# A change to a kernel

A Trainium2 kernel in Tile. Each change is traced through the code before it is run; then its result is given, and at the end why.

## The inputs

From the reference program:

~~~python
D_MODEL = 1024
BATCH = 1
SEQ = 1024
DEPTH = 2
GRID_W = 64
CTX_LEN = 256
N_MIXERS = 2
RET_HEADS = 4
RET_QK_DIM = D_MODEL // RET_HEADS
RET_V_DIM = 2 * D_MODEL // RET_HEADS
RET_CHUNK = 128
DECAY_EXP_FWD = 5.0
DECAY_EXP_BWD = 5.5
ROPE_BASE = 10000.0
CONV_WIDTH = 3
FFN_HIDDEN = -(-8 * D_MODEL // (3 * 256)) * 256
N_RET_LAYERS = (DEPTH + N_MIXERS - 1) // N_MIXERS
N_CONV_LAYERS = DEPTH // N_MIXERS
EPS = 1e-6
kernel_name = "hybrid_retention_shortconv_dit"
_drawn_inputs = setup_inputs
def setup_inputs(seed: int = 0) -> dict:
    key = jax.random.key(seed)
    ks = jax.random.split(key, 20)
    D, F = D_MODEL, FFN_HIDDEN
    nrm = jax.random.normal
    f32 = jnp.float32
    return {
        "x": nrm(ks[0], (BATCH, SEQ, D), f32),
        "c": nrm(ks[1], (BATCH, D), f32),
        "ctx": nrm(ks[2], (BATCH, CTX_LEN, D), f32),
        "c_ctx": nrm(ks[3], (D,), f32),
        "ada_w": nrm(ks[4], (DEPTH, D, 6 * D), f32) * (0.5 * D ** -0.5),
        "ada_b": nrm(ks[5], (DEPTH, 6 * D), f32) * 0.02,
        "norm_mix": 1.0 + 0.02 * nrm(ks[6], (DEPTH, D), f32),
        "norm_ffn": 1.0 + 0.02 * nrm(ks[7], (DEPTH, D), f32),
        "ret_w_qkvg": nrm(ks[8], (N_RET_LAYERS, D, 6 * D), f32) * D ** -0.5,
        "ret_w_o": nrm(ks[9], (N_RET_LAYERS, 2 * D, D), f32) * (2 * D) ** -0.5,
        "conv_w_in": nrm(ks[10], (N_CONV_LAYERS, D, 3 * D), f32) * D ** -0.5,
        "conv_w": nrm(ks[11], (N_CONV_LAYERS, CONV_WIDTH, D), f32) * CONV_WIDTH ** -0.5,
        "conv_w_out": nrm(ks[12], (N_CONV_LAYERS, D, D), f32) * D ** -0.5,
        "ffn_w1": nrm(ks[13], (DEPTH, D, F), f32) * D ** -0.5,
        "ffn_w3": nrm(ks[14], (DEPTH, D, F), f32) * D ** -0.5,
        "ffn_w2": nrm(ks[15], (DEPTH, F, D), f32) * F ** -0.5,
        "final_norm": 1.0 + 0.02 * nrm(ks[16], (D,), f32),
    }
def setup_inputs(seed=0):
    import zlib
    import numpy as np
    out = dict(_drawn_inputs(seed))
    spreads = {}
    factors = {'norm_mix': 3.885, 'norm_ffn': 6.457, 'final_norm': 2.85}
    for name, (base, spread) in spreads.items():
        noise = np.random.default_rng([zlib.crc32(name.encode()), seed]).standard_normal(out[name].shape)
        drawn = base * np.exp(spread * noise) if base else spread * noise
        out[name] = __import__('jax').numpy.asarray(drawn.astype(out[name].dtype))
    for name, factor in factors.items():
        out[name] = (out[name] * factor).astype(out[name].dtype)
    return out
~~~

## The kernel

This version passes the check below.

~~~python
from collections import deque
from contextlib import ExitStack
import numpy as np
import concourse.bass as bass
import concourse.tile as tile
from concourse import mybir
from concourse._compat import with_exitstack
from concourse.masks import make_identity
F32 = mybir.dt.float32
F32R = mybir.dt.float32r
I32 = mybir.dt.int32
AF = mybir.ActivationFunctionType
ALU = mybir.AluOpType
P = 128
D = 1024
T = 1024
CTX = 256
TB = 512
NTB = T // TB
KT = D // P
HEADS = 4
DK = 256
DV = 512
NCH = T // P
NCX = CTX // P
FH = 2816
FT = FH // P
EPS = 1e-6
R_O = ((0, 6), (6, 6), (12, 4))
R_F = ((0, 6), (6, 6), (12, 6), (18, 4))
R_C = ((0, 4), (4, 4))
C_ADAB = 0
C_NMIX = 96
C_NFFN = 112
C_FIN = 128
C_CONV = 136
N_COLS = 160
N_UNITS = 38
N_EXTRA = 6
N_TILES = 13
W_AHEAD = 8
E_GROUP = 3
@with_exitstack
def hybrid_kernel(ctx: ExitStack, tc: tile.TileContext, a: dict):
    nc = tc.nc
    const = ctx.enter_context(tc.tile_pool(name="const", bufs=1))
    up = ctx.enter_context(tc.tile_pool(name="up", bufs=N_UNITS))
    tp = ctx.enter_context(tc.tile_pool(name="tp", bufs=N_TILES))
    sm = ctx.enter_context(tc.tile_pool(name="sm", bufs=4))
    dr = ctx.enter_context(tc.tile_pool(name="dr", bufs=1, space=bass.MemoryType.DRAM))
    pp = ctx.enter_context(
        tc.tile_pool(name="pp", bufs=8, space=bass.MemoryType.PSUM, reuse_waits="tile")
    )
    def unit():
        return up.tile([P, 2, 512], F32R, tag="u", name="u")
    def raw():
        return up.tile([P, 1024], F32, tag="u", name="raw")
    def ttile():
        return tp.tile([P, 512], F32, tag="t", name="tt")
    first_phase = ExitStack()
    extra = {"e": first_phase.enter_context(tc.tile_pool(name="ep", bufs=N_EXTRA))}
    def raw2():
        return extra["e"].tile([P, 1024], F32, tag="e", name="raw2")
    def next_phase():
        first_phase.close()
        extra["l"] = ctx.enter_context(tc.tile_pool(name="lp", bufs=2 * N_EXTRA))
    def ttile2():
        return extra["l"].tile([P, 512], F32, tag="l", name="t2")
    def bank():
        return pp.tile([P, 512], F32, tag="p", name="ps")
    cols = const.tile([P, N_COLS], F32, name="cols")
    nc.sync.dma_start(cols, a["cols"])
    cc = const.tile([P, KT, 2], F32, name="cc")
    nc.sync.dma_start(cc, a["cc"])
    sc = const.tile([P, KT, 2], F32, name="sc")
    nc.scalar.activation(sc, cc, AF.Silu)
    ident = const.tile([P, P], F32, name="ident")
    make_identity(nc, ident)
    ones = const.tile([P, P], F32, name="ones")
    nc.vector.memset(ones, 1.0)
    hooks = deque()
    def nothing():
        pass
    def unit_done(n=1):
        for _ in range(n):
            if hooks:
                work = hooks.popleft()
                work()
                if work is nothing:
                    return
    def flush():
        while hooks:
            hooks.popleft()()
    def split(dst_hi, dst_lo, src, eng=None):
        nc.scalar.copy(dst_hi, src)
        (eng or nc.vector).tensor_sub(dst_lo, src, dst_hi.bitcast(F32))
    def mm3(ps, w_hi, w_lo, x_hi, x_lo, first, last, group=True):
        kw = {} if group else {"skip_group_check": True}
        nc.tensor.matmul(ps, w_hi, x_lo, start=first, stop=False, **kw)
        nc.tensor.matmul(ps, w_lo, x_hi, start=False, stop=False, **kw)
        nc.tensor.matmul(ps, w_hi, x_hi, start=False, stop=last, **kw)
    def rsqrt(dst, v, n):
        s = sm.tile([P, 8], I32, tag="rs_i", name="rs_i")
        nc.vector.tensor_scalar(
            s[:, :n], v.bitcast(I32), 1, None, op0=ALU.logical_shift_right
        )
        nc.vector.tensor_scalar(
            dst.bitcast(I32), s[:, :n], -1, 1597463007, op0=ALU.mult, op1=ALU.add
        )
        for _ in range(3):
            u = sm.tile([P, 8], F32, tag="rs_u", name="rs_u")
            nc.vector.tensor_tensor(u[:, :n], dst, dst, op=ALU.mult)
            nc.vector.scalar_tensor_tensor(
                u[:, :n], u[:, :n], -0.5, v, op0=ALU.mult, op1=ALU.mult
            )
            nc.vector.scalar_tensor_tensor(
                dst, u[:, :n], 1.5, dst, op0=ALU.add, op1=ALU.mult
            )
    def to_scale(s, gain):
        nc.vector.scalar_tensor_tensor(s, s, 1.0, gain, op0=ALU.add, op1=ALU.mult)
    def ada_raw(i, b):
        out = []
        for half in range(2):
            r = raw()
            nc.sync.dma_start(r, a["ada_w"][i, b, :, half * 1024 : (half + 1) * 1024])
            out += [r[:, k * 256 : (k + 1) * 256] for k in range(4)]
        return out
    mods = {
        (i, n): const.tile([P, KT], F32, name=f"ada_{i}_{n}")
        for i, n in ((0, 2), (0, 4), (0, 3), (0, 5), (1, 1), (1, 0), (1, 2), (1, 4), (1, 3), (1, 5))
    }
    gains = {(0, 4): C_NFFN, (1, 1): C_NMIX + 8, (1, 4): C_NFFN + 8}
    todo = deque((i, n, b) for i, n in mods for b in range(4))
    def ada_next():
        if not todo:
            return
        i, n, b = todo.popleft()
        r = ada_raw(i, n * 4 + b)
        box = []
        def rows(k0, k1):
            if k0 == 0:
                box.append(ttile()[:, :256])
                nc.vector.tensor_scalar(box[0], r[0], sc[:, 0, 0:1], None, op0=ALU.mult)
            for kt in range(max(k0, 1), k1):
                nc.vector.scalar_tensor_tensor(
                    box[0], r[kt], sc[:, kt, 0:1], box[0], op0=ALU.mult, op1=ALU.add
                )
        def over_partitions():
            ps = bank()
            for j in range(2):
                nc.tensor.matmul(
                    ps[:, j : j + 1], box[0][:, j * P : (j + 1) * P], ones[:, 0:1],
                    start=True, stop=True,
                )
            o = C_ADAB + i * 48 + n * 8 + b * 2
            out = mods[i, n][:, b * 2 : b * 2 + 2]
            nc.vector.tensor_tensor(out, ps[:, :2], cols[:, o : o + 2], op=ALU.add)
            if (i, n) in gains:
                to_scale(out, cols[:, gains[i, n] + b * 2 : gains[i, n] + b * 2 + 2])
        hooks.extend(lambda k=k: rows(k, k + 2) for k in range(0, KT, 2))
        hooks.extend([nothing, over_partitions])
    def until(ready):
        while not ready():
            hooks.popleft()()
    def urgent(work):
        hooks.extendleft(reversed(work))
    def ada_both(i, chunk, mid=nothing):
        cps = bank()
        for half in range(2):
            ps = bank()
            for e in range(2):
                r = ada_raw(i, chunk * 4 + half * 2 + e)
                for kt in range(KT):
                    nc.tensor.matmul(
                        ps[:2, e * 256 : (e + 1) * 256], sc[:, kt], r[kt],
                        start=kt == 0, stop=kt == KT - 1,
                    )
            row = ttile()
            nc.scalar.copy(row[:2], ps[:2])
            if half == 0:
                mid()
            for n in range(4):
                c = half * 4 + n
                nc.tensor.transpose(
                    cps[:, 2 * c : 2 * c + 2], row[:2, n * P : (n + 1) * P], ident[:2, :2]
                )
        out = const.tile([P, KT, 2], F32, name=f"adab_{i}_{chunk}")
        o = C_ADAB + i * 48 + chunk * 8
        nc.vector.tensor_tensor(
            out, cps[:, : 2 * KT].rearrange("p (k v) -> p k v", v=2),
            cols[:, o : o + 8].unsqueeze(2).to_broadcast([P, KT, 2]), op=ALU.add,
        )
        return out
    def sq_add(acc, h, first, n=512, eng=nc.vector):
        if first:
            nc.scalar.activation(acc[:, :n], h, AF.Square)
        else:
            s = ttile()
            nc.scalar.activation(s[:, :n], h, AF.Square)
            eng.tensor_tensor(acc[:, :n], acc[:, :n], s[:, :n], op=ALU.add)
    def rstd_diag(acc, n):
        nb = n // P
        ps = bank()
        for j in range(nb):
            nc.tensor.matmul(
                ps[:, j : j + 1], acc[:, j * P : (j + 1) * P], ones[:, 0:1],
                start=True, stop=True,
            )
        v = sm.tile([P, 8], F32, tag="rs_v", name="rs_v")
        nc.vector.tensor_scalar(
            v[:, :nb], ps[:, :nb], 1.0 / D, EPS, op0=ALU.mult, op1=ALU.add
        )
        y = sm.tile([P, 8], F32, tag="rs_y", name="rs_y")
        rsqrt(y[:, :nb], v[:, :nb], nb)
        dg = ttile()
        for j in range(nb):
            nc.vector.tensor_scalar(
                dg[:, j * P : (j + 1) * P], ident, y[:, j : j + 1], None, op0=ALU.mult
            )
        return dg
    def spread(dg, n):
        rb = bank()
        nc.tensor.matmul(rb[:, :n], ones, dg[:, :n], start=True, stop=True)
        return rb
    def modulated(dst_hi, dst_lo, h, s, sh, rb, n, eng=None):
        nc.vector.scalar_tensor_tensor(
            h, h, s, rb[:, :n], op0=ALU.mult, op1=ALU.mult
        )
        if eng is None:
            nc.scalar.activation(dst_hi, h, AF.Identity, bias=sh)
            nc.vector.scalar_tensor_tensor(
                dst_lo, h, sh, dst_hi.bitcast(F32), op0=ALU.add, op1=ALU.subtract
            )
        else:
            nc.scalar.activation(h, h, AF.Identity, bias=sh)
            split(dst_hi, dst_lo, h, eng)
    def load_raw(src, nk, alloc=raw):
        out = []
        for j in range(2):
            r = alloc()
            nc.sync.dma_start(r[:, : nk * P], src[:, j * nk * P : (j + 1) * nk * P])
            out.append(r)
        return out
    def pair_steps(out, src, nk):
        raws = []
        room = [None, 4]
        def part(j, kt, n):
            if room[1] == 4:
                room[:] = unit(), 0
            u, used = room
            s = slice(used * P, (used + n) * P)
            split(u[:, 0, s], u[:, 1, s], raws[j][:, kt * P : (kt + n) * P])
            for k in range(n):
                c = slice((used + k) * P, (used + k + 1) * P)
                out[kt + k, j] = (u[:, 0, c], u[:, 1, c])
            room[1] += n
        steps = [lambda: raws.extend(load_raw(src, nk))]
        used = 4
        for j in range(2):
            kt = 0
            while kt < nk:
                used %= 4
                n = min(4 - used, nk - kt)
                steps.append(lambda j=j, kt=kt, n=n: part(j, kt, n))
                used += n
                kt += n
        return steps
    def load_pair(src, nk):
        out = {}
        for step in pair_steps(out, src, nk):
            step()
        return out
    def grouped(steps, n):
        def run(i):
            for step in steps[i : i + n]:
                step()
        return [lambda i=i: run(i) for i in range(0, len(steps), n)]
    def product(xs, w, nk, tb, j):
        ps = bank()
        for kt in range(nk):
            x = xs[kt, tb]
            mm3(ps, *w[kt, j], x[:, 0], x[:, 1], kt == 0, kt == nk - 1)
        return ps
    def linear(xs, nk, blocks, tokens_first=False, between=None, pops=1):
        def one(w, tb, consume):
            until(lambda: len(w) == 2 * nk and all((kt, tb) in xs for kt in range(nk)))
            for j in range(2):
                consume(j, tb, product(xs, w, nk, tb, j), False)
                unit_done(pops)
        ws = {}
        def weights(n):
            if n < len(blocks) and n not in ws:
                src = blocks[n][0]
                ws[n] = src if isinstance(src, dict) else load_pair(src, nk)
        weights(0)
        if tokens_first:
            for tb in range(NTB):
                for n, (_, consume, *_) in enumerate(blocks):
                    weights(n + 1)
                    one(ws[n], tb, consume)
                if between is not None:
                    between(tb)
        else:
            for n, (_, consume, *_) in enumerate(blocks):
                weights(n + 1)
                for tb in range(NTB):
                    one(ws[n], tb, consume)
    def dram_steps(xs, src, k0, n):
        keys = [(k, tb) for tb in range(NTB) for k in range(n)]
        raws = {}
        def step(i):
            if i < len(keys):
                k, tb = keys[i]
                raws[i] = ttile()
                nc.sync.dma_start(raws[i], src(k0 + k, tb))
            if i >= 2:
                xs[keys[i - 2]] = in_parts(raws.pop(i - 2))
        return [lambda i=i: step(i) for i in range(len(keys) + 2)]
    def from_dram(xs, src, k0, n):
        for step in dram_steps(xs, src, k0, n):
            step()
    def in_parts(src):
        u = unit()
        split(u[:, 0], u[:, 1], src)
        return u
    S_X = {4: "21-11", 5: "22", 2: "11", 3: "12-22", 1: "11+22", 6: "11+12", 7: "21+22"}
    S_W = {4: "22", 5: "11+12", 2: "21+22", 3: "11", 1: "11+22", 6: "21-11", 7: "12-22"}
    S_ORDER = (4, 5, 2, 3, 1, 6, 7)
    S_AHEAD = 4
    def combined(parts, name, eng):
        if len(name) == 2:
            return parts[name]
        t = ttile()
        op = ALU.add if name[2] == "+" else ALU.subtract
        eng.tensor_tensor(t, parts[name[:2]], parts[name[3:]], op=op)
        return t
    def s_operand(xs, b, n, kt):
        name = S_X[n]
        parts = {f"{i + 1}{j + 1}": (kt + 4 * i, j) for i in range(2) for j in range(2)}
        if name in parts and parts[name] in xs:
            return xs[parts[name]]
        t = combined(
            {k: b[v] for k, v in parts.items()}, name, nc.gpsimd if kt % 2 else nc.vector
        )
        u = unit()
        split(u[:, 0], u[:, 1], t)
        return u
    def strassen(xc, blocks, tail, alloc=raw):
        seq = [(p, n) for p in range(len(blocks)) for n in S_ORDER]
        raws, ws = {}, {}
        def load(p):
            if p < len(blocks) and p not in raws:
                r = load_raw(blocks[p][0], KT, alloc)
                raws[p] = {
                    f"{j + 1}{i + 1}": r[j][:, i * 512 : (i + 1) * 512]
                    for i in range(2) for j in range(2)
                }
        def weight(i):
            if i < len(seq):
                p, n = seq[i]
                t = combined(raws[p], S_W[n], nc.vector)
                u = unit()
                split(u[:, 0], u[:, 1], t)
                ws[i] = u
        ahead = [lambda: load(0)] + [lambda i=i: weight(i) for i in range(S_AHEAD)]
        return ahead, lambda: strassen_products(xc, blocks, tail, seq, ws, load, weight)
    def strassen_products(xc, blocks, tail, seq, ws, load, weight):
        banks, m = {}, {}
        for i, (p, n) in enumerate(seq):
            consume = blocks[p][1]
            if n == S_ORDER[0]:
                load(p + 1)
                blocks[p][2]()
            if i == len(seq) - tail[0]:
                tail[1]()
            until(lambda: i in ws and len(xc[n]) == 4)
            weight(i + S_AHEAD)
            first = {4: "v", 5: "z", 1: "x", 6: "y"}.get(n)
            where = first or {2: "v", 3: "z", 7: "x"}[n]
            if first:
                banks[where] = bank()
            ps, w = banks[where], ws.pop(i)
            for kt in range(4):
                c = slice(kt * P, (kt + 1) * P)
                x = xc[n][kt]
                mm3(
                    ps, w[:, 0, c], w[:, 1, c], x[:, 0], x[:, 1],
                    first is not None and kt == 0, kt == 3, False,
                )
            if n in (4, 5, 1):
                m[n] = ttile()
                nc.scalar.copy(m[n], ps)
            if n == 2:
                consume(1, 0, ps, False)
            if n == 3:
                consume(0, 1, ps, False)
                nc.vector.tensor_sub(m[4], m[4], m[5])
                nc.vector.tensor_add(m[5], m[4], ps)
                nc.vector.tensor_sub(m[5], m[5], banks["v"])
            if n == 1:
                nc.vector.tensor_add(m[5], m[5], m[1])
            if n == 6:
                nc.vector.tensor_add(m[5], m[5], ps)
                consume(1, 1, m[5], True)
            if n == 7:
                nc.vector.tensor_add(m[4], m[4], ps)
                consume(0, 0, m[4], True)
            unit_done()
    def spilled(name, *counts, shape=(P, 512)):
        if not counts:
            return dr.tile(list(shape), F32, name=name)
        return [spilled(f"{name}_{i}", *counts[1:], shape=shape) for i in range(counts[0])]
    q_d = spilled("q_d", HEADS, 2, NTB)
    k_d = spilled("k_d", HEADS, (NCH + NCX) // 2)
    v_d = spilled("v_d", HEADS, NCH + NCX)
    g_d = spilled("g_d", HEADS, NCH)
    s_d = spilled("s_d", HEADS, NTB)
    og_d = spilled("og_d", HEADS, NTB, shape=(P, 4, 512))
    u_d = spilled("u_d", FT, NTB)
    h_d = spilled("h_d", KT, NTB)
    def piece(src):
        out = []
        for e in range(2):
            r = raw2()
            nc.sync.dma_start(r, src[:, e * 1024 : (e + 1) * 1024])
            out += [r[:, :512], r[:, 512:]]
        return out
    ct = [ttile() for _ in range(KT // 2)]
    for t, src in zip(ct, a["cxT"]):
        nc.scalar.dma_start(t, src)
    ch = [ct[kt // 2][:, (kt % 2) * CTX : (kt % 2 + 1) * CTX] for kt in range(KT)]
    acc = ttile()
    for kt, h in enumerate(ch):
        sq_add(acc, h, kt == 0, CTX)
    box = {}
    s1 = ada_both(0, 1, lambda: box.update(dg=rstd_diag(acc, CTX)))
    to_scale(s1, cols[:, C_NMIX : C_NMIX + 8].unsqueeze(2).to_broadcast([P, KT, 2]))
    ctx_blocks = [a["w_kc"][0, j] for j in range(2)]
    ctx_blocks += [a["w_v"][h // 2, h % 2] for h in range(HEADS)]
    c_raws, c_ws = {}, {}
    def ctx_load(n):
        if n < 2 * len(ctx_blocks):
            c_raws[n] = piece(ctx_blocks[n // 2][n % 2])
    def ctx_weight(b, kt):
        if b < len(ctx_blocks):
            c_ws[b, kt] = in_parts(c_raws[2 * b + kt // 4][kt % 4])
    def middle():
        rb = spread(box["dg"], CTX)
        for kt, h in enumerate(ch):
            nc.vector.scalar_tensor_tensor(
                h, h, s1[:, kt, 1:2], rb[:, :CTX], op0=ALU.mult, op1=ALU.mult
            )
        ctx_load(0)
        ctx_load(1)
        for kt in range(4):
            ctx_weight(0, kt)
    sh1 = ada_both(0, 0, middle)
    ac = {}
    for kt, h in enumerate(ch):
        if kt % 2 == 0:
            x = unit()
        ac[kt] = x[:, :, (kt % 2) * CTX : (kt % 2 + 1) * CTX]
        sh = sh1[:, kt, 1:2]
        nc.scalar.activation(ac[kt][:, 0], h, AF.Identity, bias=sh)
        nc.vector.scalar_tensor_tensor(
            ac[kt][:, 1], h, sh, ac[kt][:, 0].bitcast(F32), op0=ALU.add, op1=ALU.subtract
        )
    xr = [raw() for _ in range(KT)]
    xt = {(kt, tb): xr[kt][:, tb * TB : (tb + 1) * TB] for kt in range(KT) for tb in range(NTB)}
    xc = {n: {} for n in S_ORDER}
    def load_x(tb):
        for kt in range(KT):
            nc.sync.dma_start(xt[kt, tb], a["xT"][kt, tb])
    def x_hooks(tb):
        box = {}
        def sq(k2):
            if k2 == 0:
                box["acc"] = ttile()
            for kt in (2 * k2, 2 * k2 + 1):
                sq_add(box["acc"], xt[kt, tb], kt == 0, TB, nc.gpsimd)
        def diag():
            box["dg"] = rstd_diag(box["acc"], TB)
        def mod(k2):
            if k2 == 0:
                box["rb"] = spread(box["dg"], TB)
            for kt in (2 * k2, 2 * k2 + 1):
                h = xt[kt, tb]
                nc.vector.scalar_tensor_tensor(
                    h, h, s1[:, kt, 0:1], box["rb"], op0=ALU.mult, op1=ALU.mult
                )
                nc.scalar.activation(h, h, AF.Identity, bias=sh1[:, kt, 0:1])
        return (
            [lambda k2=k2: sq(k2) for k2 in range(4)],
            [nothing, diag, nothing, nothing] + [lambda k2=k2: mod(k2) for k2 in range(4)],
        )
    def x_operand(n, kt):
        xc[n][kt] = s_operand({}, xt, n, kt)
    def operand_hooks(n):
        return [lambda kt=kt: x_operand(n, kt) for kt in range(4)]
    kdec = const.tile([P, HEADS, NCH + NCX, 2], F32, name="kdec")
    nc.scalar.dma_start(kdec, a["kdec"])
    odec = const.tile([P, HEADS, 2], F32, name="odec")
    nc.scalar.dma_start(odec, a["odec"])
    lg = [
        [float(np.float32(np.log1p(-np.exp2(-e - h)))) for e in (5.0, 5.5)]
        for h in range(HEADS)
    ]
    steps = NCX + NCH
    vs, qh, kh, sh, st, s_hl, part, loaded, gates = {}, {}, {}, {}, {}, {}, {}, {}, {}
    ss = [sm.tile([P, NCH], F32, name=f"ss{h}", bufs=1) for h in range(HEADS)]
    ys = [sm.tile([P, NCH], F32, name=f"ys{h}", bufs=1) for h in range(HEADS)]
    def chunk(n, d):
        return NCH + n if n < NCX else (n - NCX if d == 0 else NCH + NCX - 1 - n)
    def get(key, src):
        if key not in loaded:
            t = ttile2() if key[0] == "v" else ttile()
            nc.sync.dma_start(t, src)
            loaded[key] = t
    def load_update(h, n, d):
        c = chunk(n, d)
        get(("k", h, c // 2, d), k_d[h][c // 2])
        get(("v", h, c), v_d[h][c])
    def load_read(h, n, d):
        c = chunk(n, d)
        for m in range(2):
            get(("q", h, c // 4, m), q_d[h][m][c // 4])
        if d == 0:
            get(("s", h, c // 4), s_d[h][c // 4])
            get(("v", h, c), v_d[h][c])
    def value(h, c):
        if (h, c) not in vs:
            v = loaded["v", h, c]
            t = unit()
            nc.scalar.copy(t[:, 0], v)
            nc.gpsimd.tensor_sub(t[:, 1], v, t[:, 0].bitcast(F32))
            vs[h, c] = t
    def prepare_update(h, n, d):
        c = chunk(n, d)
        k = loaded["k", h, c // 2, d][:, (c % 2) * DK : (c % 2 + 1) * DK]
        kd = kdec[:, h, c, d : d + 1]
        t = tp.tile([P, 2, DK], F32R, tag="t", name="kh")
        nc.scalar.activation(t[:, 0], k, AF.Copy, scale=kd)
        nc.vector.scalar_tensor_tensor(
            t[:, 1], k, kd, t[:, 0].bitcast(F32), op0=ALU.mult, op1=ALU.subtract
        )
        kh[h, n, d] = t
        value(h, c)
    def prepare_read(h, n, d):
        if d == 0:
            value(h, chunk(n, d))
    def prepare_queries(h, n, d):
        c = chunk(n, d)
        if (h, c // 4) not in qh:
            qh[h, c // 4] = []
            for m in range(2):
                t = unit()
                split(t[:, 0], t[:, 1], loaded["q", h, c // 4, m])
                qh[h, c // 4].append(t)
        if d == 0 and (h, c // 4) not in sh:
            t = unit()
            split(t[:, 0], t[:, 1], loaded["s", h, c // 4])
            sh[h, c // 4] = t
    def update(h, n, d):
        c = chunk(n, d)
        if n == 0:
            st[d] = [bank(), bank()]
        v, k = vs[h, c], kh[h, n, d]
        for m in range(2):
            mm3(
                st[d][m], k[:, 0, m * P : (m + 1) * P], k[:, 1, m * P : (m + 1) * P],
                v[:, 0], v[:, 1], n == 0, True, n == 0,
            )
        if n >= NCX - 1:
            f = float(np.exp((n - NCX + 1) * P * lg[h][d]))
            s_hl[d] = []
            for m in range(2):
                s = unit()
                nc.scalar.activation(s[:, 0], st[d][m], AF.Copy, scale=f)
                nc.vector.scalar_tensor_tensor(
                    s[:, 1], st[d][m], f, s[:, 0].bitcast(F32),
                    op0=ALU.mult, op1=ALU.subtract,
                )
                s_hl[d].append(s)
    def read(h, n, d):
        c = chunk(n, d)
        q = qh[h, c // 4]
        t0 = slice((c % 4) * P, (c % 4 + 1) * P)
        ops = bank()
        for m in range(2):
            mm3(
                ops, q[m][:, 0, t0], q[m][:, 1, t0],
                s_hl[d][m][:, 0], s_hl[d][m][:, 1], m == 0, m == 1 and d == 1,
            )
        if d == 0:
            v, s = vs[h, c], sh[h, c // 4]
            mm3(ops, s[:, 0, t0], s[:, 1, t0], v[:, 0], v[:, 1], False, True)
        od = odec[:, h, d : d + 1]
        if (h, c) not in part:
            ob = ttile2()
            nc.scalar.activation(ob, ops, AF.Copy, scale=od)
            part[h, c] = ob
            return
        o = part[h, c]
        nc.vector.scalar_tensor_tensor(o, ops, od, o, op0=ALU.mult, op1=ALU.add)
        sq = ttile()
        nc.scalar.activation(sq, o, AF.Square, accum_out=ss[h][:, c : c + 1])
    def rms(h):
        vv = sm.tile([P, 8], F32, tag="rs_v", name="rs_v")
        nc.vector.tensor_scalar(vv, ss[h], 1.0 / DV, EPS, op0=ALU.mult, op1=ALU.add)
        rsqrt(ys[h], vv, NCH)
    def gate(h, c):
        if c < NCH:
            gt = ttile()
            nc.sync.dma_start(gt, g_d[h][c])
            gates[h, c] = gt
    def finish(h, c):
        gt = gates[h, c]
        nc.vector.scalar_tensor_tensor(
            gt, part[h, c], ys[h][:, c : c + 1], gt, op0=ALU.mult, op1=ALU.mult
        )
        ot = bank()
        for b in range(4):
            nc.tensor.transpose(ot[:, b * P : (b + 1) * P], gt[:, b * P : (b + 1) * P], ident)
        og = ttile()
        nc.scalar.copy(og, ot)
        t0 = (c % 4) * P
        nc.scalar.dma_start(
            og_d[h][c // 4][:, :, t0 : t0 + P], og.rearrange("p (b t) -> p b t", b=4)
        )
        gate(h, c + 2)
    def og_of(k, tb):
        return og_d[k // 4][tb][:, k % 4]
    seq = [(None, [(0, n) for n in range(NCX)])]
    for h in range(HEADS):
        for n in range(NCX, steps):
            if n < steps - 1:
                nxt = [(h, n)]
            else:
                nxt = [(h + 1, m) for m in range(NCX)] if h + 1 < HEADS else []
            seq.append(((h, n), nxt))
    def ahead(i, on_read, on_update, d):
        if i < len(seq):
            if seq[i][0] is not None:
                on_read(*seq[i][0], d)
            for u in seq[i][1]:
                on_update(*u, d)
    def start():
        for i in range(3):
            for d in range(2):
                ahead(i, load_read, load_update, d)
        for d in range(2):
            ahead(0, prepare_read, prepare_update, d)
    def no_update(h, n, d):
        pass
    def ctx_out(b, t, ps):
        out = ttile()
        nc.scalar.copy(out, ps)
        if b >= 2:
            nc.scalar.dma_start(v_d[b - 2][NCH + t], out)
            return
        for e in range(2):
            nc.scalar.dma_start(
                k_d[2 * b + e][NCH // 2][:, t * DK : (t + 1) * DK], out[:, e * DK : (e + 1) * DK]
            )
    def ctx_layer(tail):
        load_x(0)
        ctx_load(2)
        load_x(1)
        for kt in range(4, KT):
            ctx_weight(0, kt)
        for b in range(len(ctx_blocks)):
            ps = [bank() for _ in range(NCX)]
            if b == len(ctx_blocks) - 1:
                urgent(tail)
            for kt in range(KT):
                if kt % 4 == 0:
                    ctx_load(2 * b + 3 + kt // 4)
                ctx_weight(b + 1, kt)
                w = c_ws.pop((b, kt))
                for t in range(NCX):
                    x = ac[kt][:, :, t * P : (t + 1) * P]
                    mm3(ps[t], x[:, 0], x[:, 1], w[:, 0], w[:, 1], kt == 0, kt == KT - 1)
                if kt % 2 == 1:
                    unit_done(2 if b > 1 and kt % 4 == 1 else 1)
            for t in range(NCX):
                ctx_out(b, t, ps[t])
    T_ORDER = (4, 2, 6, 3, 5, 1, 7)
    T_PIECE = {4: "22", 2: "21", 6: "11", 5: "12"}
    def by_tokens(blocks):
        seq = [(p, n) for p in range(len(blocks)) for n in T_ORDER]
        raws, ws = {}, {}
        def load(i):
            if i < len(seq) and seq[i][1] in T_PIECE:
                p, n = seq[i]
                name = T_PIECE[n]
                raws[p, name] = piece(blocks[p][0][int(name[0]) - 1, int(name[1]) - 1])
        def weight(i, kt):
            if i < len(seq):
                p, n = seq[i]
                parts = {k: r[kt] for (b, k), r in raws.items() if b == p}
                ws[i, kt] = in_parts(combined(parts, S_W[n], nc.vector))
        def loads():
            load(0)
            load(1)
        ahead = [loads] + [lambda kt=kt: weight(0, kt) for kt in range(4)]
        return ahead, lambda at={}: by_tokens_products(blocks, seq, ws, load, weight, at)
    def by_tokens_products(blocks, seq, ws, load, weight, at):
        banks, pa, pb = {}, {}, {}
        for i, (p, n) in enumerate(seq):
            if i in at:
                at[i]()
            load(i + 2)
            until(lambda: len(xc[n]) == 4 and len(ws) >= 4)
            consume = blocks[p][1]
            w = [ws.pop((i, kt)) for kt in range(4)]
            for t in range(4):
                weight(i + 1, t)
                own = n in (4, 6, 3, 1)
                if own:
                    banks[t] = bank()
                ps = banks[t]
                for kt in range(4):
                    x = xc[n][kt][:, :, t * P : (t + 1) * P]
                    mm3(
                        ps, x[:, 0], x[:, 1], w[kt][:, 0], w[kt][:, 1],
                        own and kt == 0, kt == 3, False,
                    )
                if n == 4:
                    pa[t] = ttile()
                    nc.scalar.copy(pa[t], ps)
                if n == 2:
                    consume(1, t, ps, False)
                    pb[t] = ttile()
                    nc.vector.tensor_sub(pb[t], pa[t], ps)
                if n in (6, 3, 1):
                    nc.vector.tensor_add(pb[t], pb[t], ps)
                if n in (3, 7):
                    nc.vector.tensor_add(pa[t], pa[t], ps)
                if n == 5:
                    consume(0, 4 + t, ps, False)
                    nc.vector.tensor_sub(pa[t], pa[t], ps)
                if n == 1:
                    consume(1, 4 + t, pb[t], True)
                if n == 7:
                    consume(0, t, pa[t], True)
                unit_done()
            blocks[p][2](n)
    def turned(h, c0, k2):
        ps = bank()
        for e in range(2):
            for m in range(2):
                o = e * DK + m * P
                nc.tensor.transpose(ps[:, o : o + P], k2[m][:, e * P : (e + 1) * P], ident)
        t = ttile()
        nc.scalar.copy(t, ps)
        nc.scalar.dma_start(k_d[h][c0 // 2], t)
    def scores(h, tb, qs, ks):
        ps = bank()
        for c in range(4):
            o = c * P
            for m in range(2):
                nc.tensor.matmul(
                    ps[:, o : o + P], ks[m][:, o : o + P], qs[m][:, o : o + P],
                    start=m == 0, stop=m == 1,
                )
        t = ttile()
        nc.vector.tensor_tensor(
            t.rearrange("p (c i) -> p c i", c=4), ps.rearrange("p (c i) -> p c i", c=4),
            mask[:, h].unsqueeze(1).to_broadcast([P, 4, P]), op=ALU.mult,
        )
        nc.scalar.dma_start(s_d[h][tb], t)
    rope = {}
    def load_rope():
        rope["t"] = [raw(), raw()]
        for e in range(2):
            nc.scalar.dma_start(rope["t"][e], a["rope"][:, e])
        mask_t = ttile()
        nc.scalar.dma_start(mask_t, a["mask"])
        rope["mask"] = mask_t.rearrange("p (h i) -> p h i", h=HEADS)
    def rotary(alloc, done):
        early = {}
        def consume(j, tb, ps, own):
            cos, sin = (r[:, tb * TB : (tb + 1) * TB] for r in rope["t"])
            if not own:
                early[tb] = ttile(), ttile()
                for t, f in zip(early[tb], (cos, sin)):
                    nc.vector.tensor_tensor(t, ps, f, op=ALU.mult)
                return
            c, s = early.pop(tb)
            t = ttile()
            nc.gpsimd.tensor_tensor(t, ps, sin if j else cos, op=ALU.mult)
            nc.gpsimd.tensor_tensor(ps, ps, cos if j else sin, op=ALU.mult)
            def sums():
                r = alloc()
                out = [r[:, :TB], r[:, TB:]]
                if j:
                    nc.vector.tensor_sub(out[0], c, t)
                    nc.vector.tensor_add(out[1], s, ps)
                else:
                    nc.vector.tensor_sub(out[0], t, s)
                    nc.vector.tensor_add(out[1], ps, c)
                done(tb, out)
            urgent([nothing, sums])
        return consume
    def head_blocks(h):
        qs = {}
        def queries(tb, out):
            qs[tb] = out
            for m in range(2):
                nc.scalar.dma_start(q_d[h][m][tb], out[m])
        def keys(tb, ks):
            def both():
                for e in range(2):
                    turned(h, tb * 4 + e * 2, [k[:, e * 2 * P : (e + 1) * 2 * P] for k in ks])
            hooks.extend([lambda: scores(h, tb, qs[tb], ks), both])
        return [
            (a["w_q"][h], rotary(raw2, queries), nothing),
            (a["w_k"][h], rotary(raw, keys), nothing),
        ]
    def valued(p):
        def consume(j, c, ps, own):
            t = ps
            if not own:
                t = ttile()
                nc.scalar.copy(t, ps)
            nc.scalar.dma_start(v_d[2 * p + j][c], t)
        return consume
    def gated(p):
        def consume(j, c, ps, own):
            t = ps if own else ttile()
            nc.scalar.activation(t, ps, AF.Silu)
            nc.scalar.dma_start(g_d[2 * p + j][c], t)
        return consume
    def between(n):
        if n in (4, 6, 5, 7):
            ada_next()
    (sq0, mod0), (sq1, mod1) = x_hooks(0), x_hooks(1)
    hooks.extend(sq0 + mod0)
    for f, g in zip(sq1, operand_hooks(4)):
        hooks.extend([f, g])
    hooks.extend(operand_hooks(2) + mod1)
    for n in T_ORDER[2:]:
        hooks.extend(operand_hooks(n))
    v_ahead, v_products = by_tokens(
        [(a["w_v"][p], valued(p), between if p else lambda n: None) for p in range(2)]
    )
    qk_ahead, qk_products = strassen(
        xc, [x for h in range(HEADS) for x in head_blocks(h)], (S_AHEAD, lambda: urgent(g_ahead)), raw2
    )
    g_ahead, g_products = by_tokens([(a["w_g"][p], gated(p), between) for p in range(2)])
    last = 2 * len(T_ORDER) - 1
    def close():
        next_phase()
        start()
    ctx_layer(v_ahead)
    v_products({last - 1: load_rope, last: lambda: urgent(qk_ahead)})
    mask = rope["mask"]
    qk_products()
    rope.clear()
    g_products({last: close})
    xs_first, w_first = {}, {}
    n_first = R_O[0][1]
    for i, (r, _) in enumerate(seq):
        for d in range(2):
            ahead(i, read, update, d)
            ahead(i + 1, prepare_read, prepare_update, d)
            ahead(i + 2, prepare_queries, no_update, d)
            ahead(i + 3, load_read, load_update, d)
            unit_done(2 if i >= len(seq) - 4 else 1)
            if i == len(seq) - W_AHEAD and d == 0:
                hooks.extend(pair_steps(w_first, a["w_o"][:, : n_first * 256], n_first))
                hooks.extend(grouped(dram_steps(xs_first, og_of, 0, n_first), 2))
        if r is not None and r[1] == steps - 1:
            h = r[0]
            rms(h)
            for c in range(2):
                gate(h, c)
            hooks.extend([nothing] * 2)
            hooks.extend(lambda h=h, c=c: finish(h, c) for c in range(NCH))
    first = {}
    for n in range(4):
        until(lambda: len(w_first) == 2 * n_first and len(xs_first) == NTB * n_first)
        first[n // 2, n % 2] = product(xs_first, w_first, n_first, n // 2, n % 2)
        unit_done(2)
    H = {}
    def out_proj(src, ranges, w, gate, consume, residual, keep=True, pre=None, early=None, then=()):
        accs = [ttile() for _ in range(NTB)]
        o = 0
        given = pre or early
        def load_h(pr):
            if pr < KT // 2:
                for tb in range(NTB):
                    for kt in (2 * pr, 2 * pr + 1):
                        H[kt, tb] = ttile() if pr == 0 else ttile2()
                        nc.sync.dma_start(H[kt, tb], residual(kt, tb))
        H.clear()
        load_h(0)
        hooks.append(lambda: load_h(1))
        for r, (k0, n) in enumerate(ranges):
            final = r == len(ranges) - 1
            xs, w_next = given
            if not final:
                given = {}, {}
                k1, n1 = ranges[r + 1]
                o1 = o + n * 1024
                hooks.extend(pair_steps(given[1], w[:, o1 : o1 + n1 * 256], n1))
                hooks.extend(dram_steps(given[0], src, k1, n1))
            if r == len(ranges) - 2:
                hooks.extend(then)
            blocks = []
            for pr in range(4):
                def add(j, tb, ps, _, pr=pr, r=r, final=final):
                    kt = pr * 2 + j
                    if j == 0 and tb == 0 and not final:
                        ada_next()
                    if r == 0 and j == 0 and tb == 0 and pr:
                        urgent([lambda: load_h(pr + 1)])
                    until(lambda: (kt, tb) in H)
                    h = H[kt, tb]
                    nc.vector.scalar_tensor_tensor(
                        h, ps, gate[:, kt : kt + 1], h, op0=ALU.mult, op1=ALU.add
                    )
                    if final:
                        sq_add(accs[tb], h, kt == 0)
                        if keep:
                            nc.scalar.dma_start(h_d[kt][tb], h)
                blocks.append([w[:, o : o + n * 256], add])
                o += n * 256
            if r == 0 and pre is not None:
                for (tb, j), ps in w_next.items():
                    blocks[0][1](j, tb, ps, False)
                blocks.pop(0)
            else:
                blocks[0][0] = w_next
            def between(tb):
                box = {}
                def diag():
                    box["dg"] = rstd_diag(accs[tb], TB)
                def bank_of(i, step):
                    if i == 0:
                        box["rb"] = spread(box["dg"], TB)
                    step(box["rb"])
                steps = [lambda i=i, f=f: bank_of(i, f) for i, f in enumerate(consume(tb))]
                hooks.extend([nothing] * (1 - tb) + [diag, nothing] + [nothing] * (1 - tb) + steps)
            linear(xs, n, blocks, final, between if final else None, 2 if final else 3)
    def h_of(kt, tb):
        return h_d[kt][tb]
    def u_of(k, tb):
        return u_d[k][tb]
    def early_steps(src, w, n):
        xs, ws = {}, {}
        steps = pair_steps(ws, w[:, : n * 256], n) + dram_steps(xs, src, 0, n)
        return (xs, ws), grouped(steps, E_GROUP)
    def modulator(xs, s, sh):
        def one(kt, tb, rb):
            x = unit()
            modulated(
                x[:, 0], x[:, 1], H[kt, tb], s[:, kt : kt + 1], sh[:, kt : kt + 1], rb, TB,
                nc.gpsimd if kt % 3 == 1 else nc.vector,
            )
            xs[kt, tb] = x
        return lambda tb: [lambda rb, kt=kt: one(kt, tb, rb) for kt in range(KT)]
    def up_layer(xs, w_plain, blocks, n_plain, tail):
        tiles = dict(H)
        xc = {n: {} for n in S_ORDER}
        def operands(n):
            def one(kt):
                xc[n][kt] = s_operand(xs, tiles, n, kt)
            return [lambda kt=kt: one(kt) for kt in range(4)]
        ahead, products = strassen(xc, blocks[n_plain:], (7, lambda: hooks.extend(tail)))
        hooks.extend(operands(4) + ahead)
        for n in (3, 1, 6, 7):
            hooks.extend(operands(n))
        plain = [(w_plain, *blocks[0][1:])] + blocks[1:n_plain]
        linear(xs, KT, plain, True, None, 4)
        for n in (5, 2):
            for f in operands(n):
                f()
        products()
        flush()
    def ffn(i, xs, w_plain, consume, keep, then=()):
        sv = {}
        def pair(pr):
            def act(j, tb, ps, own):
                t = ps if own else ttile()
                nc.scalar.activation(t, ps, AF.Silu)
                sv[pr, j, tb] = t
            def mul(j, tb, ps, own):
                t = sv.pop((pr, j, tb))
                nc.vector.tensor_tensor(t, t, ps, op=ALU.mult)
                nc.scalar.dma_start(u_d[pr * 2 + j][tb], t)
            return [(a["w1"][i, pr], act, ada_next if pr % 2 else nothing), (a["w3"][i, pr], mul, nothing)]
        early, tail = early_steps(u_of, a[f"w2_{i}"], R_F[0][1])
        up_layer(xs, w_plain, [x for pr in range(FT // 2) for x in pair(pr)], 2, tail)
        out_proj(u_of, R_F, a[f"w2_{i}"], mods[i, 5], consume, h_of, keep, None, early, then)
    fx, w_plain = {}, {}
    out_proj(
        og_of, R_O, a["w_o"], mods[0, 2], modulator(fx, mods[0, 4], mods[0, 3]),
        lambda kt, tb: a["xT"][kt, tb], pre=(xs_first, first),
        then=grouped(pair_steps(w_plain, a["w1"][0, 0], KT), 2),
    )
    xs, w_conv = {}, {}
    ffn(
        0, fx, w_plain, modulator(xs, mods[1, 1], mods[1, 0]), True,
        grouped(pair_steps(w_conv, a["w_ci"][1, 0], KT), 2),
    )
    def conv_tap(k, ft):
        o = C_CONV + k * 8 + ft
        return cols[:, o : o + 1]
    cx = {}
    def conv_blocks(pr):
        def gates_c(j, tb, ps, own):
            t = ps
            if not own:
                t = ttile()
                nc.scalar.copy(t, ps)
            cx[pr, j, tb] = t
        def gated_x(j, tb, ps, own):
            t = cx[pr, j, tb]
            nc.vector.tensor_tensor(t, t, ps, op=ALU.mult)
        def conv(j, tb, ps, own):
            ft = pr * 2 + j
            y = ttile()
            x, other = cx[pr, j, tb], cx[pr, j, 1 - tb]
            nc.scalar.activation(y, x, AF.Copy, scale=conv_tap(1, ft))
            pieces = [(0, y[:, 1:], x[:, : TB - 1]), (2, y[:, : TB - 1], x[:, 1:])]
            if tb == 0:
                pieces.append((2, y[:, TB - 1 :], other[:, :1]))
            else:
                pieces.append((0, y[:, :1], other[:, TB - 1 :]))
            for k, dst, src in pieces:
                nc.vector.scalar_tensor_tensor(
                    dst, src, conv_tap(k, ft), dst, op0=ALU.mult, op1=ALU.add
                )
            nc.vector.tensor_tensor(y, y, ps, op=ALU.mult)
            nc.scalar.dma_start(u_d[ft][tb], y)
        return [
            (a["w_ci"][1, pr], gates_c, nothing), (a["w_ci"][2, pr], gated_x, nothing),
            (a["w_ci"][0, pr], conv, nothing),
        ]
    early, tail = early_steps(u_of, a["w_co"], R_C[0][1])
    up_layer(xs, w_conv, [x for pr in range(4) for x in conv_blocks(pr)], 2, tail)
    fx, w_plain = {}, {}
    out_proj(
        u_of, R_C, a["w_co"], mods[1, 2], modulator(fx, mods[1, 4], mods[1, 3]), h_of,
        early=early, then=grouped(pair_steps(w_plain, a["w1"][1, 0], KT), 2),
    )
    def result(tb):
        def one(kt, rb):
            t = ttile()
            nc.vector.scalar_tensor_tensor(
                t, H[kt, tb], cols[:, C_FIN + kt : C_FIN + kt + 1], rb,
                op0=ALU.mult, op1=ALU.mult,
            )
            nc.sync.dma_start(a["outT"][kt * P : (kt + 1) * P, tb * TB : (tb + 1) * TB], t)
        return [lambda rb, kt=kt: one(kt, rb) for kt in range(KT)]
    ffn(1, fx, w_plain, result, False)
    flush()
def _constants():
    tok = np.arange(T)
    n = DK // 4
    freqs = (10000.0 ** (-np.arange(n) / n)).astype(np.float32)
    ang = np.concatenate(
        [pos.astype(np.float32)[None] * freqs[:, None] for pos in (tok // 64, tok % 64)]
    ).astype(np.float64)
    rope = np.stack([np.cos(ang), np.sin(ang)], axis=1)
    h = np.arange(HEADS)
    lf = np.log1p(-np.exp2(-5.0 - h)).astype(np.float32).astype(np.float64)
    lb = np.log1p(-np.exp2(-5.5 - h)).astype(np.float32).astype(np.float64)
    scale = DK**-0.5
    p = np.arange(P)
    kdec = np.zeros((P, HEADS, NCH + NCX, 2), np.float64)
    for c in range(NCH):
        i = (c * P + p)[:, None]
        kdec[:, :, c, 0] = np.exp(-(i + 1) * lf) * scale
        kdec[:, :, c, 1] = np.exp((i - T) * lb) * scale
    for c in range(NCX):
        i = (c * P + p)[:, None]
        kdec[:, :, NCH + c, 0] = np.exp((CTX - 1 - i) * lf) * scale
        kdec[:, :, NCH + c, 1] = np.exp(i * lb) * scale
    odec = np.stack([np.exp((p[:, None] + 1) * lf), np.exp((P - p[:, None]) * lb)], axis=2)
    j, i = p[:, None, None], p[None, None, :]
    both = np.where(j < i, 1.0, np.where(j == i, 2.0, np.exp((j - i) * (lf + lb)[None, :, None])))
    mask = both * np.exp(-(j + 1) * lf[None, :, None]) * scale
    return {
        "rope": rope.astype(np.float32),
        "kdec": kdec.astype(np.float32),
        "odec": odec.astype(np.float32),
        "mask": mask.astype(np.float32).reshape(P, -1),
    }
def _blocks(w, nk):
    return w.reshape(nk, P, -1, 2, P).transpose(2, 1, 3, 0, 4).reshape(-1, P, nk * 256)
def _col(v):
    return v.reshape(-1, KT, P).transpose(2, 0, 1).reshape(P, -1)
def _layout(i):
    w = i["ret_w_qkvg"][0]
    perm = np.arange(DK).reshape(2, 2, DK // 4).transpose(1, 0, 2).reshape(-1)
    wq = [w[:, h * DK : (h + 1) * DK][:, perm] for h in range(HEADS)]
    wk = [w[:, D + h * DK : D + (h + 1) * DK][:, perm] for h in range(HEADS)]
    def pieces(x):
        x = x.reshape(2, 4, P, -1, 2, 512).transpose(3, 4, 0, 2, 1, 5)
        return x.reshape(-1, 2, 2, P, 2048)
    def rows(w2, ranges):
        return np.concatenate(
            [
                _blocks(w2[k0 * P : (k0 + n) * P], n).transpose(1, 0, 2).reshape(P, -1)
                for k0, n in ranges
            ], axis=1,
        )
    arrays = {
        "xT": i["x"][0].reshape(NTB, TB, KT, P).transpose(2, 0, 3, 1),
        "cxT": i["ctx"][0].reshape(CTX, KT // 2, 2, P).transpose(1, 3, 2, 0)
        .reshape(KT // 2, P, 2 * CTX),
        "cc": np.stack([_col(i["c"][0]), _col(i["c_ctx"])], axis=2),
        "cols": np.concatenate(
            [_col(i["ada_b"]), _col(i["norm_mix"]), _col(i["norm_ffn"]), _col(i["final_norm"]),
             _col(i["conv_w"][0])], axis=1,
        ),
        "ada_w": np.stack(
            [x.reshape(KT, P, -1, 256).transpose(2, 1, 0, 3).reshape(-1, P, KT * 256)
             for x in i["ada_w"]]
        ),
        "w_q": np.concatenate([_blocks(x, KT) for x in wq]),
        "w_k": np.concatenate([_blocks(x, KT) for x in wk]),
        "w_kc": pieces(np.concatenate(wk, axis=1)),
        "w_v": pieces(w[:, 2 * D : 4 * D]),
        "w_g": pieces(w[:, 4 * D :]),
        "w_o": rows(i["ret_w_o"][0], R_O),
        "w1": np.stack([_blocks(x, KT) for x in i["ffn_w1"]]),
        "w3": np.stack([_blocks(x, KT) for x in i["ffn_w3"]]),
        "w2_0": rows(i["ffn_w2"][0], R_F),
        "w2_1": rows(i["ffn_w2"][1], R_F),
        "w_ci": _blocks(i["conv_w_in"][0], KT).reshape(3, 4, P, KT * 256),
        "w_co": rows(i["conv_w_out"][0], R_C),
    }
    arrays.update(_constants())
    return {k: np.ascontiguousarray(v) for k, v in arrays.items()}
def kernel(**inputs):
    import concourse.bacc as bacc
    from concourse.bass_utils import run_bass_kernel_spmd
    given = _layout({k: np.asarray(v) for k, v in inputs.items()})
    nc = bacc.Bacc("TRN2", target_bir_lowering=False, num_devices=1)
    arrays, aps = {}, {}
    for name, v in given.items():
        arrays[f"in_{name}"] = v
        aps[name] = nc.dram_tensor(
            f"in_{name}", v.shape, mybir.dt.from_np(v.dtype), kind="ExternalInput"
        ).ap()
    aps["outT"] = nc.dram_tensor("out_T", (D, T), F32, kind="ExternalOutput").ap()
    with tile.TileContext(nc) as tc:
        hybrid_kernel(tc, aps)
    r = run_bass_kernel_spmd(nc, [arrays], core_ids=[0])
    return np.ascontiguousarray(r.results[0]["out_T"].T)[None]
~~~

## The check

Each version is built for the chip and then run in the instruction-level simulator with its race detector on. The run must end, and the outputs must be finite and agree with the reference within bounds. A version can fail by a data race, a semaphore race, a deadlock, NaN or inf, wrong values, a read of memory that it has not written, or a refusal by the build. The simulator fills memory that was never written with NaN and refuses most reads of bytes that still belong to an earlier tile. Tile gives a tile its slot at its first write; tiles of one tag take their slots in the order in which the code first writes them, while other ready work may be reordered; a deadlock over slots is found when the kernel is built. The race detector takes semaphore waits and drains, with what follows from them, as order. Queue order serves between TensorE's matmuls and transposes, except in the row-tile case below; on another engine it does not order a compute instruction's write after an earlier compute instruction's read, whatever the distance. It also counts as data races, when nothing orders them, two engines on one PSUM bank and 32-partition quadrant, reads included; two matmuls from different row tiles of one tiling mode into one bank and quadrant; and two Pool instructions in which different Q7 cores both read or both write the same 16 partitions, the cores being counted from each operand's start partition. A wait on an engine's compute instruction covers its earlier compute instructions. Most reads of SBUF or PSUM bytes last written under another tensor's name are refused, padding included.

## Change 1, to the kernel above

~~~diff
--- before.py
+++ after.py
@@ -135,8 +135,7 @@
         if not todo:
             return
         i, n, b = todo.popleft()
-        r = ada_raw(i, n * 4 + b)
-        box = []
+        r, box = [], []
         def rows(k0, k1):
             if k0 == 0:
                 box.append(ttile()[:, :256])
@@ -157,6 +156,7 @@
             nc.vector.tensor_tensor(out, ps[:, :2], cols[:, o : o + 2], op=ALU.add)
             if (i, n) in gains:
                 to_scale(out, cols[:, gains[i, n] + b * 2 : gains[i, n] + b * 2 + 2])
+        hooks.extend([lambda: r.extend(ada_raw(i, n * 4 + b)), nothing])
         hooks.extend(lambda k=k: rows(k, k + 2) for k in range(0, KT, 2))
         hooks.extend([nothing, over_partitions])
     def until(ready):
@@ -832,7 +832,7 @@
             nc.scalar.dma_start(g_d[2 * p + j][c], t)
         return consume
     def between(n):
-        if n in (4, 6, 5, 7):
+        if n in (4, 6, 3, 5, 7):
             ada_next()
     (sq0, mod0), (sq1, mod1) = x_hooks(0), x_hooks(1)
     hooks.extend(sq0 + mod0)
@@ -911,7 +911,7 @@
             for pr in range(4):
                 def add(j, tb, ps, _, pr=pr, r=r, final=final):
                     kt = pr * 2 + j
-                    if j == 0 and tb == 0 and not final:
+                    if j == 0 and tb == 0 and not final and pr % 2:
                         ada_next()
                     if r == 0 and j == 0 and tb == 0 and pr:
                         urgent([lambda: load_h(pr + 1)])
@@ -989,7 +989,7 @@
                 t = sv.pop((pr, j, tb))
                 nc.vector.tensor_tensor(t, t, ps, op=ALU.mult)
                 nc.scalar.dma_start(u_d[pr * 2 + j][tb], t)
-            return [(a["w1"][i, pr], act, ada_next if pr % 2 else nothing), (a["w3"][i, pr], mul, nothing)]
+            return [(a["w1"][i, pr], act, ada_next), (a["w3"][i, pr], mul, nothing)]
         early, tail = early_steps(u_of, a[f"w2_{i}"], R_F[0][1])
         up_layer(xs, w_plain, [x for pr in range(FT // 2) for x in pair(pr)], 2, tail)
         out_proj(u_of, R_F, a[f"w2_{i}"], mods[i, 5], consume, h_of, keep, None, early, then)
~~~

### Trace

1. The hunks, in order:
   - `ada_next`: the two `raw()` loads (tag "u", 38 slots) move into a hook followed by `nothing`. Each call queues 8 hooks instead of 6.
   - `between`: it also fires at n=3, touching the hook queue and `todo`.
   - `add` in `out_proj`: it calls `ada_next` only for odd `pr`.
   - `pair` in `ffn`: `ada_next` is attached to every w1 block.

2. Does the closure load the wrong slice? `i, n, b` are locals of one call and are never rebound. `r` is filled before `rows` pops, because the queue is FIFO. This closes.

3. Are modulations ready in time? `todo` holds 40.
   - v gives 5 and g gives 10, so 15 precede the first `out_proj`, which needs 12.
   - Its two non-final ranges add 4, making 19.
   - FFN 0 calls it for pr 1..10 (`linear` ignores the third entry for pr 0), making 29. 24 are needed.
   - The w2 ranges add 6, making 35. The conv range adds 2, making 37, with 36 needed.
   - FFN 1 finishes 40 before `mods[1, 5]` is used, and `flush()` drains them.
   
   The counts suffice.

4. How deep is the queue entering `qk_products`? Before ctx it holds 52 hooks. `ctx_layer` leaves 28..52, and these empty by v product i=5. Then four pops happen per product.
   - i=7 ends with 8, and i=8 with 4.
   - i=9 reaches 0 and adds 8.
   - i=10 reaches 4 and adds 8 through the new n=3, giving 12.
   - i=11 gives 8+8=16, and i=12 gives 12.
   - i=13: `urgent(qk_ahead)` adds 5, four pops leave 13, and the call makes 21.
   
   With 6 hooks and no n=3 call, the same walk gives 9.

5. How fast does it drain? `unit_done()` pops one per product, seven per block. `urgent([nothing, sums])` uses four of those, with the sums falling in the next block's first two products.
   - Block 0 leaves 16 and block 1 leaves 13.
   - In block 2 the key sums run `hooks.extend([lambda: scores(...), both])`. `scores(0, 0)` stands 14th.
   - Three backlog pops per block put it at block 6, product n=3. `scores(0, 1)` follows in block 7.
   
   Before the change it was popped in block 2, and tb=1 in block 3.

6. Who holds tag "e", six slots? Both `strassen` weight loads (two per block) and the query `sums` (two per head) use `raw2`. `scores` is the last reader of `qs`.
   - Head 0 queries take slots freed by block 0 weights.
   - Head 1 queries, traced in block 3, can take the block 3 weight slots after weight index 6, traced at product index 2 of block 3.
   - `load(5)` and `load(6)` follow, each on the previous block's weight slots.
   - In block 5, head 2's queries ask for two more. The six are q0 (2), q1 (2) and block 6 weights (2).
   
   Release needs either `scores(0, ·)`, traced in blocks 6 and 7, or the last block 6 weight, traced at product index 2 of block 6.

7. Can later work run first and free them? Tag "t" has 13 slots, first written in code order.
   - While head 2's sums are blocked, they keep the four `early` tiles, two `t` tiles, and the `m[4]`, `m[5]` passed as `ps`: 8.
   - Block 5 adds `m[4]`, `m[5]` (10), then the `early` pair at n=2 (12).
   - At n=3 the second pair would make 14.
   
   It waits for the sums. Every later "t" tile waits behind it, among them the `combined` temporaries for block 6 weights, such as "11+12", and the tile that `scores` writes. The sums wait for those readers to free "e", which closes a cycle.

8. Did head 1 already lock? Its 8 held tiles, plus block 3's `m[4]`, `m[5]`, the last weight temporary and one `early` pair, make 13. The weight temporary comes first, so "e" is released and head 1 passes. The old backlog freed q0 before head 2 asked, so the "e" cycle did not exist.

9. Tag "u" also tightens: 28 operands, 2 rope tiles and the delayed key tiles leave few slots for weights and the deferred ada pair. That adds pressure without being needed for the finding.

10. The fewer `ada_next` calls in `out_proj` do no harm by step 3. The first fault met is the slot cycle between "e" and "t" in block 5 of the query/key products. It rests on code order within tags, so reordering other ready work does not escape it. The forecast is a deadlock found at build.

Verdict before the run: it deadlocks (chance of passing: 12 in 100).

### Result

The version deadlocked.

~~~text
DeadlockException: Deadlock detected!
Tile raw2_3360 (needed by I-3361, InstTensorTensor from kernel.py::800) is waiting for a slot of tag 'e' of pool 'ep' (bufs=6); all of that tag's slots are held by raw2_2706, raw2_2731, raw2_3033, raw2_3058, raw2_3336, raw2_3338.
Tile tt_3408 (needed by I-3410, InstTensorTensor from kernel.py::787) is waiting for a slot of tag 't' of pool 'tp' (bufs=13); all of that tag's slots are held by tt_2358, tt_3198, tt_3221, tt_3243, tt_3244, tt_3262, tt_3263, tt_3269, tt_3314, tt_3333, tt_3358, tt_3383, tt_3407.
If the tiles on a line above must be live at the same time, raise bufs= for their tag or give some of them another tag.
  line 1150, in kernel: with tile.TileContext(nc) as tc:
~~~

## Trying a fix

Steps 4 to 7 found it: `raw2_3360` is the head 2 query sum waiting on six "e" tiles, and `tt_3408` waits behind thirteen "t" tiles. The 21 queued hooks must be emptied before `qk_products()`; `g_products` leaves about 30 ahead of the `finish` hooks, so flush there too.

~~~diff
--- before.py
+++ after.py
@@ -856,7 +856,9 @@
     v_products({last - 1: load_rope, last: lambda: urgent(qk_ahead)})
     mask = rope["mask"]
+    flush()
     qk_products()
     rope.clear()
     g_products({last: close})
+    flush()
     xs_first, w_first = {}, {}
     n_first = R_O[0][1]
~~~

With an empty queue `scores(0, 0)` and `scores(0, 1)` are traced in block 2, before head 2 asks for "e". The second flush keeps head 0's eight `part` tiles from meeting all eight of head 1's in the twelve "l" slots. All modulation counts stay. The risk is "t" after `start()`: 11 held tiles plus one ada box make 12 of 13. The denser `ada_next` calls in the FFN, where "u" is nearly full, remain untested. Chance of passing: 77 in 100.

The patched version passed the check.

The run confirms that the patched version builds and passes; it was not run on a chip. The first `flush()` removes the cycle; the second stands after `qk_products()` and has no part in it. Together they give up spreading the queued ada work into `qk_products` and the retention loop. No run tested either call alone, so the "l" risk is unproven. "must be emptied" is too strong: 9 hooks passed. "about 30 ahead of the `finish` hooks" is false: `g_products` leaves 28 hooks, and 18 of them are popped before the `finish` hooks are queued, leaving 10.

## Why change 1 failed

The rule behind the message decides this: a slot stays held until the last access to its tile, here a read, has run, and when all slots are held, later tiles of its tag wait in code order. The last reader here is a hook, so the length of the queue sets how long the query tiles live. Before the change only 9 hooks stood in the queue when `qk_products` began, and `scores` for head 0 was popped in blocks 2 and 3, before head 2 asked for "e".

On a chip. The build stops while the instructions are being ordered, so no program exists and nothing reaches a chip.

The trace in hindsight. The cause is right. Steps 4 to 7 decided it: backlog 21, `scores(0, 0)` in block 6, the "e" holders and the "e"/"t" cycle.

Step 4, "leaves 28..52": `ctx_layer` pops 32 of 52+5, leaving 25; the queue still empties at i=5.

Step 7, "keep the four `early` tiles... : 8" leaves out the mask and the ada `box` as held tiles: 10 are held. So "(10)" is 12, "(12)" would be 14, and "At n=3 the second pair would make 14" is false: the n=2 pair already does.

Step 8, "Its 8 held tiles": again 10, and 13 is reached with the weight temporary, before the `early` pair. Its conclusion for head 1 stands.

Step 9 rightly set the "u" pressure aside: the message names no "u" tile.

To carry over. When a change adds hooks to a shared queue, recount the backlog and find the block in which each last reader, here `scores`, is popped. Then count every live tile of the small tags at that point, long-lived ones such as the mask and an ada `box` included.
